# A change to a kernel

A Trainium2 kernel in raw Bass. Each change is traced through the code before it is run; then its result is given, and at the end why.

## The inputs

From the reference program:

~~~python
D_MODEL = 1024
BATCH = 1
SEQ = 512
DEPTH = 1
DEC_BATCH = 8
DEC_SEQ = 1
PAST_LEN = 4096
PAGE_SIZE = 128
HEAD_SIZE = 64
C_RWKV = D_MODEL // 2
N_RWKV_HEADS = C_RWKV // HEAD_SIZE
D_DECAY_LORA = 64
D_ICLR_LORA = 64
D_GATE_LORA = 128
GN_EPS = 64e-5
C_CONV = D_MODEL // 2
CONV_WIDTH = 31
N_MEM = 256
N_XHEADS = 4
XHEAD_DIM = D_MODEL // N_XHEADS
D_FF = -(-8 * D_MODEL // (3 * 256)) * 256
W_RWKV = 3 * C_RWKV + D_DECAY_LORA + D_ICLR_LORA + D_GATE_LORA
W_IN = W_RWKV + 2 * C_CONV + 2 * D_MODEL
NORM_EPS = 1e-6
LN_EPS = 1e-5
kernel_name = "rwkv7_conformer_gated_hybrid_step"
~~~

The reference program's inputs, by name, type and shape:

~~~text
x_prompt: float32 [1, 512, 1024]
x_sample: float32 [8, 1, 1024]
mem_prompt: float32 [1, 256, 1024]
state_rwkv: float32 [1, 8, 8, 64, 64]
state_shift: float32 [1, 8, 1792]
state_conv: float32 [1, 8, 30, 512]
cache_mem_k: float32 [1, 8, 256, 4, 256]
cache_mem_v: float32 [1, 8, 256, 4, 256]
w_in: float32 [1, 1024, 4864]
tshift_mu: float32 [1, 1792]
decay_w0: float32 [1, 512]
decay_w2: float32 [1, 64, 512]
iclr_a0: float32 [1, 512]
iclr_a2: float32 [1, 64, 512]
gate_g2: float32 [1, 128, 512]
k_k: float32 [1, 512]
k_a: float32 [1, 512]
r_k: float32 [1, 8, 64]
lnx_g: float32 [1, 512]
lnx_b: float32 [1, 512]
w_out_rwkv: float32 [1, 512, 1024]
glu_b: float32 [1, 1024]
conv_w: float32 [1, 31, 512]
conv_b: float32 [1, 512]
conv_ln_g: float32 [1, 512]
conv_ln_b: float32 [1, 512]
w_pw: float32 [1, 512, 1024]
b_pw: float32 [1, 1024]
merge_gate_b: float32 [1, 2048]
w_out: float32 [1, 1024, 1024]
g_mix_pre: float32 [1, 1024]
g_mix_post: float32 [1, 1024]
g_mem: float32 [1, 1024]
w_q: float32 [1, 1024, 1024]
w_k: float32 [1, 1024, 1024]
w_v: float32 [1, 1024, 1024]
w_o_x: float32 [1, 1024, 1024]
g_x_pre: float32 [1, 1024]
g_x_post: float32 [1, 1024]
g_ffn_pre: float32 [1, 1024]
g_ffn_post: float32 [1, 1024]
w_gate_up: float32 [1, 1024, 5632]
w_down: float32 [1, 2816, 1024]
~~~

## The kernel

This version passes the check below. Parts that the changes do not touch are left out, as marked.

~~~python
import concourse.bass as bass
from concourse import mybir
F32 = mybir.dt.float32
F32R = mybir.dt.float32r
ALU = mybir.AluOpType
ACT = mybir.ActivationFunctionType
AX = mybir.AxisListType
P = 128
D = 1024
KT = D // P
T = 512
B = 8
NT = T + B
# ... lines 14 to 21 left out
MEM = 256
CACHE_SLOTS = 11
XH, XHD = 4, D // 4
# ... lines 25 to 38 left out
B_MIX = 54
B_OUT = 70
B_Q = 78
B_O = 86
B_UP = 94
B_DOWN = 138
N_BLOCKS = B_DOWN + 3 * KT
DOWN_KT = (8, 8, 6)
# ... lines 47 to 56 stand in the diff
    return B_Q // 2 + sum(n % 2 == m % 2 for n in Q_ORDER[:Q_ORDER.index(m)])
def piece_no(t, m, h):
    if t == 0:
        return m + 6 if h else m
    return N_PIECES[1] + ((m + 6 if m < 2 else m + 8) if h else (m if m < 6 else m + 2))
RAW_SLOTS = 4
STEP_ENGINES = [("gram_b", "v"), ("gram_k", "v"), ("gram_a", "v"), ("tok_kv", "a"), ("tok_b", "a"), ("akv", "a"),
# ... lines 64 to 78 left out
def hybrid_step_kernel(nc, A, O):
# ... lines 80 to 83 left out
    cursor = [(nc.sbuf_base + 63) // 64 * 64]
    def buf(name, shape, dt=F32):
        size = 4
        for n in shape[1:]:
            size *= n
        t = nc.alloc_sbuf_tensor_at(name, shape, dt, offset=cursor[0])
        cursor[0] += (size + 31) // 32 * 32
        assert cursor[0] <= nc.sbuf_usable_end, (name, cursor[0])
        return t
    ident = buf("ident", [P, P])
# ... lines 94 to 104 left out
    w_raw = buf("w_raw", [P, RAW_SLOTS, KT, P])
    w_hi = buf("w_hi", [P, 2, KT, P], F32R)
    w_lo = buf("w_lo", [P, 2, KT, P], F32R)
    h_hi = buf("h_hi", [P, KT, NT], F32R)
    h_lo = buf("h_lo", [P, KT, NT], F32R)
# ... lines 110 to 121 left out
    pair_base = cursor[0]
# ... lines 123 to 152 left out
    cursor[0] = shared
# ... lines 154 to 161 left out
    cursor[0] = pair_base
    gate_b = buf("gate_b", [P, KT, NT])
    kt = buf("kt", [P, KT, MEM])
    v_tok = buf("v_tok", [P, 2, D])
# ... lines 166 to 179 left out
    k_base = cursor[0]
    v_fm = buf("v_fm", [P, KT, MEM])
    cursor[0] = k_base
    k_tok = buf("k_tok", [P, 2, D])
    cursor[0] = pair_base + 4 * KT * NT
    mem_tok = buf("mem_tok", [P, 2, D])
    mem_fm = buf("mem_fm", [P, KT, MEM])
    vt = buf("vt", [B, 6, C])
    win_rows = buf("win_rows", [120, 2, C])
    cursor[0] = shared
    x_res = buf("x_res", [P, KT, NT])
    y_buf = buf("y_buf", [P, KT, NT])
    sq_acc = buf("sq_acc", [P, NT])
    sq_tmp = buf("sq_tmp", [P, 2, NT])
    stream_end = cursor[0]
    sc = buf("sc", [P, 2, B * XH])
    prob_s = buf("prob_s", [B * XH // 2, MEM])
    prob_c = buf("prob_c", [P, 2, B * XH])
    stat = buf("stat", [P, 2, 16])
    stat_s = buf("stat_s", [B * XH // 2, 2, 2])
# ... lines 200 to 212 stand in the diff
    wy_hi = buf("wy_hi", [P, 2, KT, P], F32R)
    wy_lo = buf("wy_lo", [P, 2, KT, P], F32R)
    assert cursor[0] <= attn_base + 4 * D * 9
    cursor[0] = pair_base
    wx_hi = buf("wx_hi", [P, 2, KT, P], F32R)
    wx_lo = buf("wx_lo", [P, 2, KT, P], F32R)
    assert cursor[0] <= pair_base + 4 * KT * NT
    cursor[0] = pair_base + 4 * KT * NT
    wz_hi = buf("wz_hi", [P, 2, KT, P], F32R)
    wz_lo = buf("wz_lo", [P, 2, KT, P], F32R)
    assert cursor[0] == attn_base
    cursor[0] = attn_base
# ... lines 225 to 228 left out
    cursor[0] = stream_end
    f_hi = buf("f_hi", [P, FT, NT], F32R)
    assert cursor[0] <= attn_base
    cursor[0] = attn_base
# ... lines 233 to 235 left out
    cursor[0] = stream_end
    y_tok = buf("y_tok", [P, T // P, D])
    ys_tok = buf("ys_tok", [B, D])
    ps = nc.alloc_psum_tensor("ps", [P, 8, 512], F32)
    def sem(name):
        return nc.alloc_semaphore(name)
    w_landed = [sem(f"w_landed{i}") for i in range(RAW_SLOTS)]
    w_hi_ready, w_lo_ready, block_done = sem("w_hi_ready"), sem("w_lo_ready"), sem("block_done")
    out_taken = [sem("out_taken0"), sem("out_taken1")]
# ... lines 245 to 253 left out
    norm_scaled, norm_hi, norm_lo = sem("norm_scaled"), sem("norm_hi"), sem("norm_lo")
    class Norm:
        squares, stats, rsqrt, scaled, hi, lo = (norm_squares, norm_stats, norm_rsqrt, norm_scaled, norm_hi, norm_lo)
# ... lines 257 to 261 left out
    def link_a(ins, n=1):
# ... lines 263 to 265 left out
    def link_v(ins):
        ins.then_inc(dve_chain, 1)
        counts["v"] += 1
        nc.vector.wait_ge(dve_chain, counts["v"])
# ... lines 270 to 275 left out
    def prm_col(name, i):
        at = 0
        for n, rows in VECTORS:
            if n == name:
                return prm[:, 1, at + i:at + i + 1]
            at += rows
    def mu_col(tile):
        return prm[:, 2, tile:tile + 1]
    def two(ap):
        return ap.rearrange("p (a b) -> p a b", a=2)
# ... lines 286 to 308 stand in the diff
        for k in ks:
            if k == 0:
                pe.wait_ge(w_lo_ready, b + 1)
                if taken is not None:
                    pe.wait_ge(*taken)
            if x_ready is not None:
                pe.wait_ge(x_ready[0], x_ready[1] + k + 1)
            for n, (w, x) in enumerate(((hi, x_hi), (hi, x_lo), (lo, x_hi))):
                mm = nc.tensor.matmul(ps[:, 2 * (b % 2) + h, 0:TOK_N[t][h]], w[:, k, :], x[:, k, TOK[t][h]],
                                      start=(k == 0 and n == 0), stop=(k == KT - 1 and n == 2))
        if ks[-1] == KT - 1:
            mm.then_inc(block_done if h else a_done, 1)
    def dense(pe, b, s, x_hi, x_lo, kts=KT, k0=0, x0=0, width=HALF, parts=2, first=True, last=True,
              taken=None, x_ready=None, more=0):
        hi, lo = weights(b)
        pe.wait_ge(w_lo_ready, b + 1 + more)
        if taken is not None:
            pe.wait_ge(out_taken[s], taken)
        for k in range(k0, k0 + kts):
            if x_ready is not None:
                pe.wait_ge(x_ready[0], x_ready[1] + k + 1)
            for n, (w, x) in enumerate(((hi, x_hi), (hi, x_lo), (lo, x_hi))):
# ... lines 331 to 335 left out
        if k0 + kts == block_kts(b):
            mm.then_inc(block_done, 1)
    def wide_rows(slot):
        return slot.rearrange("p k c -> p (k c)").rearrange("p (k c) -> p k c", k=2)
    def dense_values(pe, a, u):
        b = B_V + 4 * a + u
        pe.wait_ge(w_lo_ready, b + 1)
# ... lines 343 to 350 left out
        mm.then_inc(block_done, 1)
# ... lines 352 to 355 left out
    def split_hi(b, more=0, more4=0):
        nc.scalar.wait_ge(w_landed[b % RAW_SLOTS], 16 * (b // RAW_SLOTS + 1) + 16 * more4)
        if freed(b) is not None:
            nc.scalar.wait_ge(block_done, freed(b) + more)
        kts = block_kts(b)
        nc.scalar.activation(weights(b)[0][:, 0:kts], w_raw[:, b % RAW_SLOTS, 0:kts], ACT.Copy).then_inc(w_hi_ready, 1)
# ... lines 362 to 371 left out
    def act_rsqrt(norm, out, src, eps_col):
        log_exp_table()
        nc.scalar.wait_ge(norm.stats, norm.turn + 1)
        link_a(nc.scalar.activation(out, src, ACT.Ln, bias=eps_col))
        nc.scalar.activation(out, out, ACT.Exp, scale=-0.5).then_inc(norm.rsqrt, 1)
    def act_split(norm, src, hi, tiles=KT):
        for k in range(tiles):
            nc.scalar.wait_ge(norm.scaled, norm.tiles + k + 1)
            nc.scalar.activation(hi[:, k], src[:, k], ACT.Copy).then_inc(norm.hi, 1)
    def dve_scale_split(norm, x, scale, gain, tmp, lo, hi, tiles=KT):
        nc.vector.wait_ge(norm.rsqrt, norm.turn + 1)
        for k in range(tiles + 1):
# ... lines 384 to 386 left out
            if k:
                nc.vector.wait_ge(norm.hi, norm.split + k)
                nc.vector.tensor_tensor(lo[:, k - 1], tmp[:, k - 1], hi[:, k - 1].bitcast(F32), ALU.subtract
                                        ).then_inc(norm.lo, 1)
# ... lines 391 to 404 left out
    class Post:
        squares, added, stats, rsqrt, x_ready = post_squares, post_added, post_stats_mm, post_rsqrt, post_x_ready
# ... lines 407 to 409 left out
        def wait_x(self, engine, k):
            if k % 2:
                engine.wait_ge(self.x_ready, self.odds + k // 2 + 1)
# ... lines 413 to 416 left out
    attn_exp, attn_max, conv_hi, conv_lo = sem("attn_exp"), sem("attn_max"), sem("conv_hi"), sem("conv_lo")
# ... lines 418 to 423 left out
    merged, mixed_hi, mixed_lo, o_hi = sem("merged"), sem("mixed_hi"), sem("mixed_lo"), sem("o_hi")
    o_lo, o_kept, o_turned, prob_ready = sem("o_lo"), sem("o_kept"), sem("o_turned"), sem("prob_ready")
    prob_s_ready, prob_s_turned, prob_t_ready, prob_turned = sem("prob_s_ready"), sem("prob_s_turned"), sem("prob_t_ready"), sem("prob_turned")
    prob_z_ready, q_stored, q_taken, q_turned = sem("prob_z_ready"), sem("q_stored"), sem("q_taken"), sem("q_turned")
# ... lines 428 to 437 left out
    cache_landed = [sem(f"cache_landed{i}") for i in range(CACHE_SLOTS)]
# ... lines 439 to 442 left out
    with nc.Block() as block:
        @block.sync
        def _(sp):
            def load(b, src, more=0, kts=KT):
                if not (isinstance(b, int) and b < RAW_SLOTS):
                    sp.wait_ge(w_lo_ready, b - RAW_SLOTS + 1 + more)
                sp.dma_start(w_raw[:, b % RAW_SLOTS, 0:kts], src).then_inc(w_landed[b % RAW_SLOTS], 16)
            def load_parameters():
                at = 0
                for name, rows in VECTORS:
# ... lines 453 to 455 left out
                    sp.dma_start(p_rows[at:at + rows, 1, :], src).then_inc(prm_landed, 16)
# ... lines 457 to 474 left out
            for a in range(2):
                for u in range(4):
                    b = B_V + 4 * a + u
                    sp.wait_ge(w_lo_ready, b - RAW_SLOTS + 1)
                    sp.dma_start(wide_rows(w_raw[:, b % RAW_SLOTS]),
                                 weight_view("w_v")[:, 2 * u:2 * u + 2, 512 * a:512 * (a + 1)]
                                 ).then_inc(w_landed[b % RAW_SLOTS], 16)
# ... lines 482 to 485 left out
                         more=4 * i, kts=KT // 2)
            for m in range(KT):
                load(B_OUT + m, weight_view("w_out")[:, :, P * m:P * m + P])
            def load_cache(t):
                name, j = ("cache_mem_k", t) if t < 2 * B else ("cache_mem_v", t - 2 * B)
                if t == 0:
# ... lines 492 to 498 stand in the diff
                        sp.wait_ge(k_used, old + 1)
                    else:
                        sp.wait_ge(v_used, old - 2 * B + 1)
                src = A[name][0][j // 2].rearrange("(m p) h d -> m p (h d)", p=P)[j % 2]
# ... lines 503 to 514 stand in the diff
            t = CACHE_SLOTS
            for b in range(B):
                if b >= 2:
                    sp.wait_ge(k_used, 2 * (b - 1))
                sp.dma_start(q_bc[:, b % 2], q_scratch[b].partition_broadcast(P)).then_inc(q_landed[b % 2], 16)
                if b == 1:
                    for m in range(4, 6):
                        load(B_O + m, weight_view("w_o_x")[:, :, P * m:P * m + P])
                while t < 4 * B and t - CACHE_SLOTS < 2 * (b - 1):
                    load_cache(t)
                    t += 1
            while t < 4 * B:
                load_cache(t)
                t += 1
            for m in range(6, KT):
                load(B_O + m, weight_view("w_o_x")[:, :, P * m:P * m + P])
# ... lines 531 to 538 left out
            for u in range(8):
                col = FF * (u % 2) + P * (u // 2)
                load(B_UP + u, weight_view("w_gate_up")[:, :, col:col + P])
# ... lines 542 to 560 left out
        def _(pool):
            pool.memset(ident[:], 0.0).then_inc(ident_made, 1)
# ... lines 563 to 590 left out
            def split_lo(b, more=0):
                pool.wait_ge(w_hi_ready, b + 1 + more)
                kts = block_kts(b)
                hi, lo = weights(b)
                pool.tensor_tensor(lo[:, 0:kts], w_raw[:, b % RAW_SLOTS, 0:kts], hi[:, 0:kts].bitcast(F32),
                                   ALU.subtract).then_inc(w_lo_ready, 1)
            pool.wait_ge(consts_made, N_CONSTS)
            split_lo(0)
            split_lo(1)
            def split_lows(b0, end):
                with pool.Fori(0, (end - b0) // RAW_SLOTS) as i:
                    for u in range(RAW_SLOTS):
                        split_lo(b0 + u, more=RAW_SLOTS * i)
                for b in range(end - (end - b0) % RAW_SLOTS, end):
                    split_lo(b)
            def add_branch(post):
                for k in range(0, KT, 2):
                    pool.wait_ge(branch_scaled, post.odds + k // 2 + 1)
# ... lines 609 to 615 stand in the diff
                split_lo(b)
            add_branch(p_ffn)
        @block.tensor
        def _(pe):
            tr = nc.tensor.transpose
            def turn_rows(rows, extra, bank_of, landed, waits, done):
                for j in range(KT + 1):
# ... lines 623 to 625 left out
                    if j < KT:
                        for t in range(T // P):
                            mm = tr(ps[:, bank_of(j), P * t:P * t + P], rows[:, t, P * j:P * j + P], ident[:, :])
                    else:
                        for k in range(KT):
                            mm = tr(ps[:, bank_of(j), B * k:B * k + B], extra[:, P * k:P * k + P], ident[0:B, 0:B])
# ... lines 632 to 639 left out
            for j, n in enumerate((TAPS * NP, P, N_SHIFT)):
                mm = tr(ps[:, 2, P * j:P * j + n], p_rows[0:n, j, :], ident[0:n, 0:n])
# ... lines 642 to 661 left out
            def small(out, lhsT, rhs, start=True, stop=True):
                return nc.tensor.matmul(out, lhsT, rhs, start=start, stop=stop)
# ... lines 664 to 947 left out
            def half_sum(t, h):
# ... lines 949 to 951 left out
                small(ps[:, 6, 0:TOK_N[t][h]], model_mean[:, :], sq_acc[:, TOK[t][h]]).then_inc(post_stats_mm, 1)
            def half_next(t, h):
                q = 2 * t + h
                if h:
                    pe.wait_ge(norm_lo, KT * (q + 2))
# ... lines 957 to 960 left out
            every = range(KT)
            def rest_b(t, b0, free):
                for m in range(2, KT):
                    b = b0 + m
                    taken = (out_taken[b % 2], b // 2)
# ... lines 966 to 974 left out
            def next_a(t, b0, taken):
                for m in range(6):
# ... lines 977 to 979 left out
                    if m == 3:
                        piece(pe, b, 0, h_hi, h_lo, range(2), taken=taken(m))
                        half_next(t, 1)
                        piece(pe, b, 0, h_hi, h_lo, range(2, KT))
                    else:
                        piece(pe, b, 0, h_hi, h_lo, every, taken=taken(m),
                              x_ready=(norm_lo, KT * (2 * t + 2)) if m == 0 else None)
            def next_b(t, b0):
                for m in range(6):
                    b = b0 + m
                    piece(pe, b, 1, h_hi, h_lo, every, taken=(out_taken[b % 2], b // 2),
                          x_ready=(norm_lo, KT * (2 * t + 3)) if m == 0 else None)
            for m in range(2):
                b = B_OUT + m
                dense(pe, b, b % 2, h_hi, h_lo, taken=b // 2, x_ready=(mixed_lo, 0) if m == 0 else None)
            for m in range(2, KT):
                b = B_OUT + m
                piece(pe, b, 0, h_hi, h_lo, every, taken=(out_taken[b % 2], b // 2) if m < 4 else (a_taken, m - 3))
                if m == 3:
                    pe.wait_ge(k_tok_ready, 1)
                    turn_rows(x_tok2, xs_tok2, lambda j: 4 + j % 4, x2_landed, x_waits(x2_taken_a, x2_taken_v),
                              x2_turned)
            def x2_done():
                pe.wait_ge(x2_taken_a, KT // 2 + 1)
# ... lines 1004 to 1013 stand in the diff
                for k in range(KT):
                    mm = tr(ps[0:B, 6 + k // 4, P * (k % 4):P * (k % 4) + P], y_buf[:, k, 0:B], ident[:, :])
                mm.then_inc(q_turned, 1)
            def scores(h):
                if h == 1:
                    pe.wait_ge(q_taken, 1)
                if h >= 2:
                    pe.wait_ge(attn_exp, 4 * (h - 1))
                for t in range(T // P):
                    for d in range(2):
                        mm = small(ps[:, 4 + 2 * (h % 2) + t // 2, MEM * (t % 2):MEM * (t % 2 + 1)],
                                   y_buf[:, 2 * h + d, B + P * t:B + P * t + P], kt[:, 2 * h + d, :],
                                   start=(d == 0), stop=(d == 1))
                    mm.then_inc(score_mm, 1)
            def turn_probs(h):
                pe.wait_ge(prob_ready, h + 1)
                if h:
# ... lines 1031 to 1058 stand in the diff
                for b in range(B // 2 * g, B // 2 * (g + 1)):
                    for m in range(2):
                        t = 2 * B + 2 * b + m
                        pe.wait_ge(cache_landed[t % CACHE_SLOTS], 16 * (t // CACHE_SLOTS + 1))
                        for h in range(XH):
                            mm = small(ps[32 * h:32 * h + 1, 4 + b // 2, XHD * (b % 2):XHD * (b % 2 + 1)],
                                       prob_c[:, m, XH * b + h:XH * b + h + 1],
                                       cache[:, t % CACHE_SLOTS, XHD * h:XHD * (h + 1)], start=(m == 0), stop=(m == 1))
                        mm.then_inc(v_used, 1)
            def turn_outputs(g):
                pe.wait_ge(o_kept, g + 1)
                for b in range(B // 2):
                    for d in range(2):
                        at = XHD * (b % 2) + P * d
# ... lines 1073 to 1086 stand in the diff
            pe.wait_ge(out_taken[0], B_O // 2)
            pe.wait_ge(out_taken[1], B_O // 2)
            turn_probs(0)
            scores(2)
            weigh(0)
            turn_probs(1)
            scores(3)
# ... lines 1094 to 1100 left out
            def o_piece(m, h, ks=every, x_ready=None):
                b = B_O + m
                taken = (out_taken[b % 2], b // 2) if h else (a_taken, 11 + m) if m >= 2 else None
                piece(pe, b, h, h_hi, h_lo, ks, taken=taken)
            for h in range(XH):
                pe.wait_ge(o_lo, h + 1)
                o_piece(0, 0, ks=range(2 * h, 2 * h + 2))
# ... lines 1108 to 1118 left out
            pe.wait_ge(o_lo, XH + 1)
# ... lines 1120 to 1132 left out
            rest_b(1, B_O, lambda: pe.wait_ge(state_taken, 1))
# ... lines 1134 to 1163 left out
        def _(act):
# ... lines 1165 to 1178 left out
            go(x_stat[:, :], x_stat[:, :], ACT.Exp, scale=-0.5).then_inc(x_rsqrt, 1)
            split_hi(0)
            act.wait_ge(prm_ready, 1)
            for k in range(KT):
# ... lines 1183 to 1188 left out
                go(h_hi[:, k], h_fm[:, k], ACT.Copy).then_inc(n_mix.hi, 1)
                if k == 1:
                    split_hi(1)
            act.wait_ge(n_mix.lo, n_mix.split + KT)
# ... lines 1193 to 1197 left out
            def tile_out(b, j, tile):
                act.wait_ge(block_done, b + 1)
# ... lines 1200 to 1211 left out
            def gate_out(b, dst, col):
                act.wait_ge(block_done, b + 1)
                go(two(dst), out_view(b % 2), ACT.Sigmoid, bias=col).then_inc(out_taken[b % 2], 1)
# ... lines 1215 to 1239 left out
            def decays(p):
# ... lines 1241 to 1243 left out
                go(two(sig[:, :]), ps[:, 6:8, 0:HALF], ACT.Sigmoid, bias=prm_col("decay_w0", p)).then_inc(lora_taken, 1)
                act.wait_ge(lora_mm, 5 * p + 2)
                go(two(iclr[:, :]), ps[:, 6:8, 0:HALF], ACT.Sigmoid, bias=prm_col("iclr_a0", p)).then_inc(lora_taken, 1)
            def key_squares_and_gate(p):
                act.wait_ge(xs_ready, p + 1)
                go(tmp1[:, :], xs[:, 1], ACT.Square, scale=prm_col("k_k", p)).then_inc(kk_squares, 1)
# ... lines 1250 to 1257 left out
            def exponentials(p):
                act.wait_ge(kk_max, p + 1)
                link_a(go(kkn[:, :], kkn[:, :], ACT.Ln, scale=LN_SCALE))
                go(kkn[:, :], kkn[:, :], ACT.Exp, scale=-0.5, bias=eps[:, 3:4]).then_inc(kk_rsqrt, 1)
# ... lines 1262 to 1265 left out
                go(cum[:, :], cum[:, :], ACT.Exp, scale=-DECAY).then_inc(decays_ready, 1)
# ... lines 1267 to 1354 left out
            def key_out(m):
                b = B_K + m
                act.wait_ge(block_done, b + 1)
                go(kt[:, m], ps[:, 2 * (b % 2), 0:MEM], ACT.Copy).then_inc(out_taken[b % 2], 1)
# ... lines 1359 to 1370 left out
            act.wait_ge(n_mem.lo, n_mem.split + KT)
            link_a(go(two(rs[:, :]), ps[:, 6:8, 0:HALF], ACT.Ln, bias=eps[:, 2:3]))
            go(rs[:, :], rs[:, :], ACT.Exp, scale=-0.5).then_inc(ln_rsqrt, 1)
            key_out(3)
            split_hi(B_K + 5)
            for c in range(NP):
                act.wait_ge(conv_scaled, c + 1)
                go(conv_y[:, c], conv_y[:, c], ACT.Silu, bias=prm_col("conv_ln_b", c)).then_inc(conv_silu, 1)
            act.wait_ge(conv_silu, NP)
            for c in range(NP):
                go(h_hi[:, c], conv_y[:, c], ACT.Copy).then_inc(conv_hi, 1)
# ... lines 1382 to 1384 left out
            def gn_root(j):
# ... lines 1386 to 1389 left out
                go(ln_buf(j), ln_buf(j), ACT.Exp, scale=-0.5).then_inc(gn_rsqrt, 1)
# ... lines 1391 to 1407 left out
            for j in range(NP):
                act.wait_ge(rwkv_made, j + 1)
                go(h_hi[:, NP + j], y_fm[:, j], ACT.Copy).then_inc(rwkv_hi, 1)
            for m in range(KT):
                b = B_V + m
                split_hi(b + 1)
                if m % 4 == 3:
                    act.wait_ge(block_done, b + 1)
# ... lines 1416 to 1419 left out
            act.wait_ge(n_mem.lo, n_mem.split + KT)
# ... lines 1421 to 1437 left out
            act.dma_start(o_memv[0, 0].rearrange("(m p) h d -> p m (h d)", p=P), v_tok[:, :, :]).then_inc(mem_stored, 16)
            act.wait_ge(block_done, B_OUT)
            act.wait_ge(merged, KT)
            go(h_hi[:, :, 0:B], gate_b[:, :, T:NT], ACT.Copy).then_inc(mixed_hi, 1)
            for m in range(KT):
                go(h_hi[:, m, B:NT], gate_b[:, m, 0:T], ACT.Copy).then_inc(mixed_hi, 1)
            act.wait_ge(mixed_lo, KT)
            def post_square(post, o, done, m):
                act.wait_ge(block_done, done)
# ... lines 1447 to 1451 left out
            def branch_piece(t, b, m, h):
                n = piece_no(t, m, h)
                act.wait_ge(*((a_done, 13 + m if t else m - 1) if h == 0 else (block_done, b + 1)))
                if n >= 2:
                    act.wait_ge(post_added, n - 1)
                if h is None:
                    go(two(sq_tmp[:, n % 2]), out_view(b % 2), ACT.Square).then_inc(post_squares, 1)
                    go(two(y_buf[:, m]), out_view(b % 2), ACT.Copy).then_inc(out_taken[b % 2], 1)
                else:
                    go(sq_tmp[:, n % 2, TOK[t][h]], half_view(b, h), ACT.Square).then_inc(post_squares, 1)
                    go(y_buf[:, m, TOK[t][h]], half_view(b, h), ACT.Copy).then_inc(out_taken[b % 2] if h else a_taken, 1)
            def half_root(q):
# ... lines 1464 to 1466 left out
                go(mean, mean, ACT.Exp, scale=-0.5).then_inc(post_rsqrt, 1)
            def next_root(q):
# ... lines 1469 to 1471 left out
                go(mean, mean, ACT.Exp, scale=-0.5).then_inc(norm_rsqrt, 1)
            def next_squares(q, ks):
                for k in ks:
                    act.wait_ge(post_x_ready, KT * q + k + 1)
                    go(y_buf[:, k, TOK[q // 2][q % 2]], x_res[:, k, TOK[q // 2][q % 2]], ACT.Square).then_inc(norm_squares, 1)
            def next_highs(q, ks):
                for k in ks:
                    act.wait_ge(norm_scaled, KT * (q + 1) + k + 1)
                    go(h_hi[:, k, TOK[q // 2][q % 2]], ps[:, 4 + k % 2, 0:TOK_N[q // 2][q % 2]], ACT.Copy).then_inc(norm_hi, 1)
            def query_out(m, h):
                b = B_Q + m
                act.wait_ge(*((a_done, 6 + m + 1) if h == 0 else (block_done, finished(b))))
                if h is None:
                    go(two(y_buf[:, m]), out_view(b % 2), ACT.Copy).then_inc(out_taken[b % 2], 1)
                else:
                    go(y_buf[:, m, TOK[0][h]], half_view(b, h), ACT.Copy).then_inc(out_taken[b % 2] if h else a_taken, 1)
# ... lines 1488 to 1529 left out
            half_b_beside_norms(0, B_OUT, B_Q)
            half_root(1)
            next_squares(1, range(0, 1))
            query_out(0, 0)
            next_squares(1, range(1, 4))
            query_out(1, 0)
            next_squares(1, range(4, 7))
            query_out(2, 0)
            next_squares(1, range(7, 8))
            split_hi(B_Q + 5)
            next_root(1)
            next_highs(1, range(0, 2))
            query_out(3, 0)
            next_highs(1, range(2, 5))
            query_out(4, 0)
            next_highs(1, range(5, 8))
# ... lines 1546 to 1556 stand in the diff
                if h:
                    act.wait_ge(weighed, h)
# ... lines 1559 to 1587 stand in the diff
            exps(2)
            take_prob_t(1)
            exps(3)
            o_high(1)
            take_prob_t(2)
            sample_exps(0)
            o_high(2)
# ... lines 1595 to 1605 stand in the diff
            keep_outputs(0)
            branch_piece(1, B_O + 3, 3, 0)
            branch_piece(1, B_O + 4, 4, 0)
            keep_outputs(1)
            act.wait_ge(o_turned, 2)
            turned = ps[:, 4:8, :].rearrange("p n (b d c) -> p (n b) d c", b=2, d=2)
            for d in range(2):
                ins = go(h_hi[:, d:KT:2, 0:B], turned[:, :, d, ::32].rearrange("p b h -> p h b"), ACT.Copy)
            ins.then_inc(o_hi, 1)
            branch_piece(1, B_O + 5, 5, 0)
            branch_piece(1, B_O, 0, 1)
            split_hi(B_O + 6)
# ... lines 1618 to 1620 left out
            branch_piece(1, B_O + 1, 1, 1)
            split_hi(B_O + 7)
# ... lines 1623 to 1627 left out
            branch_piece(1, B_O + 6, 6, 0)
            branch_piece(1, B_O + 7, 7, 0)
            half_b_beside_norms(1, B_O, B_UP)
            def silu_table():
                nc.scalar.preload_act_table(ACT.Silu)
            def gate_piece(j, h):
# ... lines 1634 to 1639 left out
                else:
                    if j:
                        act.wait_ge(out_taken[1], B_UP // 2 + j)
                    act.wait_ge(block_done, b + 1)
# ... lines 1644 to 1647 left out
            def f_high(j):
                act.wait_ge(out_taken[1], B_UP // 2 + j + 1)
# ... lines 1650 to 1696 left out
        def _(dve):
            V = nc.vector
            stt, tt, ts = V.scalar_tensor_tensor, V.tensor_tensor, V.tensor_scalar
            V.memset(x_stat[:, :], 1.0).then_inc(x_squared, 1)
            dve.wait_ge(x_rsqrt, 1)
            for t in range(T // P):
                ts(x_tok[:, t], x_tok[:, t], x_stat[:, t:t + 1], None, ALU.mult).then_inc(x_scaled, 1)
            ts(xs_tok[:, :], xs_tok[:, :], x_stat[0:B, T // P:T // P + 1], None, ALU.mult).then_inc(x_scaled, 1)
# ... lines 1705 to 1713 left out
            for k in range(KT + 1):
# ... lines 1715 to 1718 left out
                if k:
                    dve.wait_ge(n_mix.hi, k)
                    tt(h_lo[:, k - 1], h_fm[:, k - 1], h_hi[:, k - 1].bitcast(F32), ALU.subtract).then_inc(n_mix.lo, 1)
            dve.wait_ge(n_mix.lo, n_mix.split + KT)
# ... lines 1723 to 1785 left out
            def sum_decays(p):
                dve.wait_ge(lora_taken, 3 * p + 1)
                link_v(V.tensor_tensor_scan(cum[:, :], scan_mask[:, :], sig[:, 0:T], 0.0, ALU.mult, ALU.add))
                tt(sig[:, 0:T], cum[:, :], sig[:, 0:T], ALU.subtract).then_inc(cum_ready, 1)
# ... lines 1790 to 1795 left out
            def key_norm(p):
                dve.wait_ge(lora_mm, 5 * p + 4)
                ts(two(kkn[:, :]), ps[:, 6:8, 0:HALF], 1e-24, None, ALU.max).then_inc(kk_max, 1)
# ... lines 1799 to 1820 left out
            def glu_rows(p):
                b0 = first_block(p)
                dve.wait_ge(block_done, b0 + 2)
# ... lines 1824 to 1911 left out
            for c in range(NP):
                tt(two(conv_y[:, c]), two(conv_y[:, c]), ps[:, 4:6, 0:HALF], ALU.subtract).then_inc(ln_centred, 1)
# ... lines 1914 to 1918 left out
            for c in range(NP):
                dve.wait_ge(conv_hi, c + 1)
                tt(h_lo[:, c], conv_y[:, c], h_hi[:, c].bitcast(F32), ALU.subtract).then_inc(conv_lo, 1)
# ... lines 1922 to 1944 left out
            for j in range(NP):
                dve.wait_ge(rwkv_hi, j + 1)
                tt(h_lo[:, NP + j], y_fm[:, j], h_hi[:, NP + j].bitcast(F32), ALU.subtract).then_inc(rwkv_lo, 1)
# ... lines 1948 to 1953 left out
            with dve.Fori(0, KT // 2) as i:
                for j in range(2):
                    ga = gate_a[:, bass.ds(2 * i + j, 1)].rearrange("p o (a b) -> p (o a) b", a=2)
                    gb = gate_b[:, bass.ds(2 * i + j, 1)].rearrange("p o (a b) -> p (o a) b", a=2)
                    m_no, taken = B_MIX + 2 * j, B_MIX // 2 + j + 1
                    dve.wait_ge(block_done, m_no + 1 + 4 * i)
                    stt(gb, out_view(0), prm[:, 1, bass.ds(2 * i + (b_pw0 + j), 1)], gb, ALU.add, ALU.mult
                        ).then_inc(out_taken[0], 1)
                    dve.wait_ge(block_done, m_no + 2 + 4 * i)
                    tt(ga, out_view(1), ga, ALU.mult).then_inc(out_taken[1], 1)
                    dve.wait_ge(out_taken[0], taken + 2 * i)
                    dve.wait_ge(out_taken[1], taken + 2 * i)
# ... lines 1966 to 1969 left out
            for m in range(KT):
                dve.wait_ge(mixed_hi, m + 2)
                tt(h_lo[:, m, B:NT], gate_b[:, m, 0:T], h_hi[:, m, B:NT].bitcast(F32), ALU.subtract).then_inc(mixed_lo, 1)
            def post_take(post, o, m):
                dve.wait_ge(post.squares, post.tiles + m + 1)
                V.tensor_copy(two(y_buf[:, m]), out_view(o % 2)).then_inc(out_taken[o % 2], 1)
# ... lines 1976 to 1981 left out
            def post_add(post, gain):
                dve.wait_ge(post.rsqrt, post.turn + 1)
                dve.wait_ge(out_taken[0], post.taken)
                dve.wait_ge(out_taken[1], post.taken)
                for k in range(KT):
                    scaled = stt(y_buf[:, k], y_buf[:, k], prm_col(gain, k), rs[:, :], ALU.mult, ALU.mult)
                    if k % 2:
                        link_v(scaled)
                        tt(x_res[:, k], x_res[:, k], y_buf[:, k], ALU.add).then_inc(post.x_ready, 1)
# ... lines 1991 to 2016 left out
            def next_split(q, ks, gain):
# ... lines 2018 to 2021 left out
                for k0 in ks[::2]:
                    for k in (k0, k0 + 1):
                        if k >= 2:
                            dve.wait_ge(norm_lo, KT * (q + 2) + k - 1)
                        stt(ps[:, 4 + k % 2, 0:width], x_res[:, k, cols], prm_col(gain, k), ps[:, 7, 0:width],
                            ALU.mult, ALU.mult).then_inc(norm_scaled, 1)
                    for k in (k0, k0 + 1):
                        dve.wait_ge(norm_hi, KT * (q + 2) + k + 1)
                        tt(h_lo[:, k, cols], ps[:, 4 + k % 2, 0:width], h_hi[:, k, cols].bitcast(F32),
                           ALU.subtract).then_inc(norm_lo, 1)
# ... lines 2032 to 2041 left out
            def halves_beside(t, post_gain, pre_gain, b_next):
# ... lines 2043 to 2058 left out
                dve.wait_ge(norm_lo, KT * (q + 3))
            halves_beside(0, "g_mix_post", "g_x_pre", B_Q)
            half_add(1, range(KT), "g_mix_post")
            next_split(1, range(KT), "g_x_pre")
            def head_max(h):
                for t in range(0, T // P, 2):
                    dve.wait_ge(score_mm, 4 * h + t + 2)
                    ins = V.tensor_reduce(stat[:, 0, 4 * h + t:4 * h + t + 2],
                                          ps[:, 4 + 2 * (h % 2) + t // 2, :].rearrange("p (t m) -> p t m", m=MEM),
                                          AX.X, ALU.max, negate=True)
                link_v(ins)
                ts(stat[:, 0, 4 * h:4 * h + 4], stat[:, 0, 4 * h:4 * h + 4], XHD ** -0.5, None, ALU.mult
                   ).then_inc(attn_max, 1)
            def head_norm(h):
# ... lines 2073 to 2083 stand in the diff
                for m in range(2):
                    t = 2 * b + m
                    dve.wait_ge(cache_landed[t % CACHE_SLOTS], 16 * (t // CACHE_SLOTS + 1))
                    for h in range(XH):
                        keys = cache[:, t % CACHE_SLOTS, XHD * h:XHD * (h + 1)]
                        ins = V.tensor_tensor_reduce(keys, keys, q_bc[:, b % 2, XHD * h:XHD * (h + 1)], 1.0, 0.0,
# ... lines 2090 to 2098 stand in the diff
                link_v(V.reciprocal(stat_s[:, g, 1:2], stat_s[:, g, 1:2]))
                ts(prob_s[:, :], prob_s[:, :], stat_s[:, g, 1:2], None, ALU.mult).then_inc(prob_s_ready, 1)
# ... lines 2101 to 2107 stand in the diff
            sample_scores(1)
            head_max(1)
# ... lines 2110 to 2115 stand in the diff
            head_norm(2)
            o_low(1)
            head_norm(3)
# ... lines 2119 to 2131 stand in the diff
            sample_norm(1)
            sample_columns(1)
            piece_add(1, 3, 0)
            piece_add(1, 4, 0)
            dve.wait_ge(o_hi, XH + 1)
            turned = ps[:, 4:8, :].rearrange("p n (b d c) -> p (n b) d c", b=2, d=2)
            for d in range(2):
                ins = tt(h_lo[:, d:KT:2, 0:B], turned[:, :, d, ::32].rearrange("p b h -> p h b"),
                         h_hi[:, d:KT:2, 0:B].bitcast(F32), ALU.subtract)
            ins.then_inc(o_lo, 1)
# ... lines 2142 to 2146 left out
            halves_beside(1, "g_x_post", "g_ffn_pre", B_UP)
            def up_piece(j, h):
                b = B_UP + 2 * j + 1
# ... lines 2150 to 2152 left out
                else:
                    dve.wait_ge(block_done, b + 1)
                    dve.wait_ge(out_taken[0], B_UP // 2 + j + 1)
                tt(y_buf[:, j, TOK[1][h]], ps[:, 2 + h, 0:TOK_N[1][h]], silu[:, TOK[1][h]], ALU.mult
                   ).then_inc(out_taken[1] if h else up_taken, 1)
            def f_low(j):
                dve.wait_ge(out_taken[1], B_UP // 2 + j + 1)
                dve.wait_ge(f_hi_ready, j + 1)
                tt(f_lo[:, j], y_buf[:, j], f_hi[:, j].bitcast(F32), ALU.subtract).then_inc(f_lo_ready, 1)
# ... lines 2162 to 2171 left out
            def up_block(j, more=0):
                b = B_UP + 2 * j + 1
                dve.wait_ge(block_done, b + 1 + 2 * more)
                dve.wait_ge(out_taken[0], B_UP // 2 + j + 1 + more)
                dve.wait_ge(f_lo_ready, j + more)
                tt(two(f_tmp[:, j % 2]), out_view(1), two(silu[:, :]), ALU.mult).then_inc(out_taken[1], 1)
                dve.wait_ge(out_taken[1], B_UP // 2 + j + 1 + more)
                dve.wait_ge(f_hi_ready, j + 1 + more)
                at = bass.ds(j + more, 1) if not isinstance(more, int) else slice(j, j + 1)
                tt(f_lo[:, at].rearrange("p o n -> p (o n)"), f_tmp[:, j % 2],
                   f_hi[:, at].rearrange("p o n -> p (o n)").bitcast(F32), ALU.subtract).then_inc(f_lo_ready, 1)
# ... lines 2183 to 2211 left out
~~~

## The check

Each version is built for the chip and then run in the instruction-level simulator with its race detector on. The run must end, and the outputs must be finite and agree with the reference within bounds. A version can fail by a data race, a semaphore race, a deadlock, NaN or inf, wrong values, a read of memory that it has not written, or a refusal by the build. The simulator fills memory that was never written with NaN and refuses most reads of bytes that still belong to an earlier tile.

## Change 1, to the kernel above

~~~diff
--- before.py
+++ after.py
@@ -47,10 +47,10 @@
 TOK_S = B + T // 2
 TOK = ((slice(0, TOK_S), slice(TOK_S, NT)), (slice(TOK_S, NT), slice(0, TOK_S)))
 TOK_N = ((TOK_S, NT - TOK_S), (NT - TOK_S, TOK_S))
-B_SKEW = (B_OUT + 2, B_O + 2)
-B_PLAIN = (B_O, B_UP + 8)
+B_SKEW = (B_OUT + 2, B_O)
+B_PLAIN = B_UP + 8
 N_PIECES = (0, 14, 30)
-Q_ORDER = (0, 1, 2, 6, 7, 3, 4, 5)
+Q_ORDER = (2, 3, 0, 1, 6, 7, 4, 5)
 def finished(b):
     return B_Q + Q_ORDER.index(b - B_Q) + 1 if B_Q <= b < B_O else b + 1
 def query_taken(m):
@@ -200,13 +200,12 @@
     q_tok = buf("q_tok", [B, D])
     cursor[0] -= 4 * D
     o_rows = buf("o_rows", [P, 2, B // 2 * XHD])
+    cursor[0] -= 4 * B // 2 * XHD
+    prob_t = buf("prob_t", [P, 2, T])
     assert cursor[0] <= small_base
     cursor[0] = attn_base
     cache = buf("cache", [P, CACHE_SLOTS, D])
     q_bc = buf("q_bc", [P, 2, D])
-    cursor[0] = pair_base
-    prob = buf("prob", [P, 2, 4, MEM])
-    prob_t = buf("prob_t", [P, 2, T])
     cursor[0] = attn_base
     x_tok2 = buf("x_tok2", [P, T // P, D])
     xs_tok2 = buf("xs_tok2", [B, D])
@@ -286,23 +285,31 @@
     def out_view(s):
         return ps[:, 2 * s:2 * s + 2, 0:HALF]
     def weights(b):
-        for t in range(2):
-            if B_SKEW[t] <= b < B_PLAIN[t]:
-                n = (b - B_SKEW[t]) % 6
-                hi, lo = ((wx_hi, wx_lo), ((wy_hi, wy_lo), (wz_hi, wz_lo))[t], (w_hi, w_lo))[n // 2]
-                return hi[:, n % 2], lo[:, n % 2]
+        if B_SKEW[0] <= b < B_PLAIN:
+            if b < B_O - 2:
+                n, slots = (b - B_SKEW[0]) % 6, ((wy_hi, wy_lo), (wx_hi, wx_lo), (w_hi, w_lo))
+            elif b < B_O:
+                n, slots = b % 2, ((wx_hi, wx_lo),)
+            else:
+                n, slots = (b - B_O) % 6, ((wx_hi, wx_lo), (w_hi, w_lo), (wz_hi, wz_lo))
+            hi, lo = slots[n // 2]
+            return hi[:, n % 2], lo[:, n % 2]
         return w_hi[:, b % 2], w_lo[:, b % 2]
     def freed(b):
-        if b < 2:
+        if b < 2 or B_SKEW[0] <= b < B_SKEW[0] + 4 or B_O + 4 <= b < B_O + 6:
             return None
-        for t in range(2):
-            if B_SKEW[t] <= b < B_SKEW[t] + 4:
-                return None
-            if B_SKEW[t] <= b < B_PLAIN[t]:
-                return b - 5
-            if t == 1 and B_PLAIN[t] <= b < B_PLAIN[t] + 2:
-                return b - 3
+        if B_O - 2 <= b < B_O:
+            return finished(b - 4)
+        if B_O <= b < B_O + 2:
+            return finished(b - 2)
+        if B_O + 2 <= b < B_O + 4:
+            return finished(b - 6)
+        if B_SKEW[0] <= b < B_PLAIN:
+            return b - 5
         return b - 1
+    def probs(h):
+        rows = y_buf[:, 2 * h:2 * h + 2].rearrange("p k n -> p (k n)")[:, 0:T // P * MEM]
+        return rows.rearrange("p (t m) -> p t m", m=MEM)
     def piece(pe, b, h, x_hi, x_lo, ks, x_ready=None, taken=None):
         hi, lo = weights(b)
         t = int(b >= B_O)
@@ -492,7 +499,7 @@
                     sp.wait_ge(x2_turned, 9)
                     sp.wait_ge(mem_stored, 32)
                 if t == 5:
-                    sp.wait_ge(block_done, finished(B_Q + 3))
+                    sp.wait_ge(block_done, finished(B_Q + 1))
                 if t >= CACHE_SLOTS:
                     old = t - CACHE_SLOTS
                     if old < 2 * B:
@@ -503,12 +510,10 @@
                 sp.dma_start(cache[:, t % CACHE_SLOTS], src).then_inc(cache_landed[t % CACHE_SLOTS], 16)
             for m in range(KT):
                 load(B_Q + m, weight_view("w_q")[:, :, P * m:P * m + P])
-            for t in range(5):
+            for t in (0, 1, 2, 3, 4, 9, 10, 5, 6, 7, 8):
                 load_cache(t)
             for m in range(4):
                 load(B_O + m, weight_view("w_o_x")[:, :, P * m:P * m + P])
-            for t in range(5, CACHE_SLOTS):
-                load_cache(t)
             sp.wait_ge(q_taken, 1)
             sp.dma_start(q_scratch, q_tok[:, :]).then_inc(q_stored, 16)
             sp.wait_ge(q_stored, 16)
@@ -609,7 +614,9 @@
                     pool.tensor_tensor(x_res[:, k], x_res[:, k], y_buf[:, k], ALU.add).then_inc(x_even_ready, 1)
             split_lows(2, B_MIX)
             split_lows(B_MIX, B_OUT)
-            for b in range(B_OUT, B_UP + 8):
+            for b in range(B_OUT, B_O + 3):
+                split_lo(b)
+            for b in range(B_O + 6, B_UP + 8):
                 split_lo(b)
             split_lows(B_UP + 8, B_DOWN - 2)
             for b in range(B_DOWN - 2, N_BLOCKS):
@@ -1004,10 +1011,10 @@
                 pe.wait_ge(x2_taken_v, KT // 2)
             rest_b(0, B_OUT, x2_done)
             next_a(0, B_Q, lambda m: (a_taken, m + 5))
-            def query_half(m):
+            def query_half(m, ks=range(KT)):
                 b = B_Q + m
-                piece(pe, b, 1, h_hi, h_lo, every, taken=(out_taken[b % 2], query_taken(m)),
-                      x_ready=(norm_lo, KT * 3) if m == 0 else None)
+                piece(pe, b, 1, h_hi, h_lo, ks, taken=(out_taken[b % 2], query_taken(m)),
+                      x_ready=(norm_lo, KT * 3) if m == Q_ORDER[0] else None)
             def turn_queries():
                 pe.wait_ge(out_taken[0], query_taken(6) + 1)
                 pe.wait_ge(out_taken[1], query_taken(7) + 1)
@@ -1031,28 +1038,30 @@
                     pe.wait_ge(prob_t_ready, h)
                 for t in range(T // P):
                     for m in range(2):
-                        mm = tr(ps[:, m, P * t:P * t + P], prob[:, h % 2, t, P * m:P * m + P], ident[:, :])
+                        mm = tr(ps[:, m, P * t:P * t + P], probs(h)[:, t, P * m:P * m + P], ident[:, :])
                 mm.then_inc(prob_turned, 1)
             def weigh(h):
                 pe.wait_ge(prob_t_ready, h + 1)
-                if h:
-                    pe.wait_ge(o_lo, h)
+                if h in (1, 3):
+                    pe.wait_ge(o_lo, (h + 1) // 2)
+                if h == 2:
+                    pe.wait_ge(attn_exp, 4 * 3)
                 for d in range(2):
                     for m in range(2):
-                        mm = small(ps[:, 2 + d, :], v_tok[:, m, XHD * h + P * d:XHD * h + P * d + P], prob_t[:, m, :],
+                        mm = small(ps[:, (4 if h == 2 else 2) + d, :], v_tok[:, m, XHD * h + P * d:XHD * h + P * d + P], prob_t[:, m, :],
                                    start=(m == 0), stop=(m == 1))
                 mm.then_inc(weighed, 1)
             half = B * XH // 2
             def turn_sample_scores(g):
                 pe.wait_ge(k_used, B * (g + 1))
-                pe.wait_ge(attn_exp, 4 * (3 + g))
+                pe.wait_ge(attn_exp, 4 * XH)
                 for m in range(2):
-                    mm = tr(ps[0:half, 4 + 2 * g, P * m:P * m + P], sc[:, m, half * g:half * (g + 1)], ident[:, :])
+                    mm = tr(ps[0:half, 6, P * m:P * m + P], sc[:, m, half * g:half * (g + 1)], ident[:, :])
                 mm.then_inc(sc_turned, 1)
             def turn_sample_probs(g):
                 pe.wait_ge(prob_s_ready, g + 1)
                 for m in range(2):
-                    mm = tr(ps[:, 5 + 2 * g, half * m:half * (m + 1)], prob_s[:, P * m:P * m + P], ident[0:half, 0:half])
+                    mm = tr(ps[:, 7, half * m:half * (m + 1)], prob_s[:, P * m:P * m + P], ident[0:half, 0:half])
                 mm.then_inc(prob_s_turned, 1)
             def sample_values(g):
                 pe.wait_ge(prob_z_ready, g + 1)
@@ -1073,14 +1082,14 @@
                         mm = tr(ps[:, 4 + 2 * g + b // 2, at:at + P], o_rows[:, g, XHD * b + P * d:XHD * b + P * (d + 1)],
                                 ident[:, :])
                 mm.then_inc(o_turned, 1)
-            for m in range(3):
+            for m in Q_ORDER[:4]:
                 query_half(m)
             for m in range(6, KT):
                 b = B_Q + m
                 dense(pe, b, b % 2, h_hi, h_lo, taken=query_taken(m))
-            query_half(3)
+            query_half(4, range(3))
             turn_queries()
-            query_half(4)
+            query_half(4, range(3, KT))
             scores(0)
             query_half(5)
             scores(1)
@@ -1546,11 +1555,9 @@
             query_out(5, 0)
             def exps(h):
                 act.wait_ge(attn_max, h + 1)
-                if h >= 2:
-                    act.wait_ge(prob_turned, h - 1)
                 for t in range(T // P):
                     j = 4 * h + t
-                    go(prob[:, h % 2, t], ps[:, 4 + 2 * (h % 2) + t // 2, MEM * (t % 2):MEM * (t % 2 + 1)], ACT.Exp,
+                    go(probs(h)[:, t], ps[:, 4 + 2 * (h % 2) + t // 2, MEM * (t % 2):MEM * (t % 2 + 1)], ACT.Exp,
                        scale=XHD ** -0.5, bias=stat[:, 0, j:j + 1], accum_out=stat[:, 1, j:j + 1]).then_inc(attn_exp, 1)
             def take_prob_t(h):
                 act.wait_ge(prob_turned, h + 1)
@@ -1559,29 +1566,32 @@
                 go(prob_t[:, :, :], ps[:, 0:2, :], ACT.Copy).then_inc(prob_t_ready, 1)
             def o_high(h):
                 act.wait_ge(weighed, h + 1)
-                go(h_hi[:, 2 * h:2 * h + 2, B:NT], ps[:, 2:4, :], ACT.Copy).then_inc(o_hi, 1)
+                go(h_hi[:, 2 * h:2 * h + 2, B:NT], ps[:, 4:6, :] if h == 2 else ps[:, 2:4, :], ACT.Copy).then_inc(o_hi, 1)
             def sample_exps(g):
                 act.wait_ge(attn_max, XH + g + 1)
-                go(prob_s[:, :], ps[0:B * XH // 2, 4 + 2 * g, 0:MEM], ACT.Exp, scale=XHD ** -0.5, bias=stat_s[:, g, 0:1],
+                go(prob_s[:, :], ps[0:B * XH // 2, 6, 0:MEM], ACT.Exp, scale=XHD ** -0.5, bias=stat_s[:, g, 0:1],
                    accum_out=stat_s[:, g, 1:2]).then_inc(attn_exp, 1)
             def keep_outputs(g):
                 act.wait_ge(v_used, B * (g + 1))
                 go(o_rows[:, g].rearrange("p (a n) -> p a n", a=2), ps[:, 4 + 2 * g:6 + 2 * g, :], ACT.Copy
                    ).then_inc(o_kept, 1)
-            for m in range(3):
-                query_out(m, 1)
-                if m < 2:
-                    split_hi(B_Q + 6 + m)
+            query_out(2, 1)
+            split_hi(B_Q + 6)
+            query_out(3, 1)
+            split_hi(B_Q + 7)
+            query_out(0, 1)
+            query_out(1, 1)
             query_out(6, None)
+            split_hi(B_O)
             query_out(7, None)
-            query_out(3, 1)
             act.wait_ge(q_turned, 1)
             go(q_tok[:, :], ps[0:B, 6:8, :].rearrange("p a n -> p (a n)"), ACT.Copy).then_inc(q_taken, 1)
+            split_hi(B_O + 1)
             query_out(4, 1)
-            split_hi(B_O)
+            split_hi(B_O + 2)
             exps(0)
             query_out(5, 1)
-            split_hi(B_O + 1)
+            split_hi(B_O + 3)
             take_prob_t(0)
             exps(1)
             o_high(0)
@@ -1595,11 +1605,9 @@
             take_prob_t(3)
             o_high(3)
             act.wait_ge(mem_stored, 32)
-            split_hi(B_O + 2)
-            split_hi(B_O + 3)
             split_hi(B_O + 4)
+            split_hi(B_O + 5)
             branch_piece(1, B_O, 0, 0)
-            split_hi(B_O + 5)
             branch_piece(1, B_O + 1, 1, 0)
             branch_piece(1, B_O + 2, 2, 0)
             sample_exps(1)
@@ -2073,11 +2081,11 @@
                 dve.wait_ge(attn_exp, 4 * h + 4)
                 link_v(V.reciprocal(stat[:, 1, 4 * h:4 * h + 4], stat[:, 1, 4 * h:4 * h + 4]))
                 for t in range(T // P):
-                    ins = ts(prob[:, h % 2, t], prob[:, h % 2, t], stat[:, 1, 4 * h + t:4 * h + t + 1], None, ALU.mult)
+                    ins = ts(probs(h)[:, t], probs(h)[:, t], stat[:, 1, 4 * h + t:4 * h + t + 1], None, ALU.mult)
                 ins.then_inc(prob_ready, 1)
             def o_low(h):
                 dve.wait_ge(o_hi, h + 1)
-                tt(h_lo[:, 2 * h:2 * h + 2, B:NT], ps[:, 2:4, :], h_hi[:, 2 * h:2 * h + 2, B:NT].bitcast(F32), ALU.subtract
+                tt(h_lo[:, 2 * h:2 * h + 2, B:NT], ps[:, 4:6, :] if h == 2 else ps[:, 2:4, :], h_hi[:, 2 * h:2 * h + 2, B:NT].bitcast(F32), ALU.subtract
                    ).then_inc(o_lo, 1)
             def sample_scores(b):
                 dve.wait_ge(q_landed[b % 2], 16 * (b // 2 + 1))
@@ -2090,9 +2098,14 @@
                                                      ALU.mult, ALU.add, sc[:, m, XH * b + h:XH * b + h + 1])
                     ins.then_inc(k_used, 1)
             half = B * XH // 2
+            def split_lo(b):
+                dve.wait_ge(w_hi_ready, b + 1)
+                dve.wait_ge(w_lo_ready, b)
+                hi, lo = weights(b)
+                tt(lo[:, :], w_raw[:, b % RAW_SLOTS], hi[:, :].bitcast(F32), ALU.subtract).then_inc(w_lo_ready, 1)
             def sample_max(g):
                 dve.wait_ge(sc_turned, g + 1)
-                link_v(V.tensor_reduce(stat_s[:, g, 0:1], ps[0:half, 4 + 2 * g, 0:MEM], AX.X, ALU.max, negate=True))
+                link_v(V.tensor_reduce(stat_s[:, g, 0:1], ps[0:half, 6, 0:MEM], AX.X, ALU.max, negate=True))
                 ts(stat_s[:, g, 0:1], stat_s[:, g, 0:1], XHD ** -0.5, None, ALU.mult).then_inc(attn_max, 1)
             def sample_norm(g):
                 dve.wait_ge(attn_exp, 4 * XH + g + 1)
@@ -2101,7 +2114,7 @@
             def sample_columns(g):
                 dve.wait_ge(prob_s_turned, g + 1)
                 V.tensor_copy(prob_c[:, :, half * g:half * (g + 1)],
-                              ps[:, 5 + 2 * g, 0:2 * half].rearrange("p (m n) -> p m n", m=2)).then_inc(prob_z_ready, 1)
+                              ps[:, 7, 0:2 * half].rearrange("p (m n) -> p m n", m=2)).then_inc(prob_z_ready, 1)
             head_max(0)
             sample_scores(0)
             head_norm(0)
@@ -2110,6 +2123,7 @@
             sample_scores(2)
             head_norm(1)
             head_max(2)
+            split_lo(B_O + 3)
             o_low(0)
             sample_scores(3)
             head_max(3)
@@ -2119,13 +2133,15 @@
             sample_max(0)
             sample_scores(4)
             sample_norm(0)
-            o_low(2)
             sample_scores(5)
             sample_columns(0)
+            o_low(2)
+            sample_scores(6)
             o_low(3)
-            sample_scores(6)
+            split_lo(B_O + 4)
             piece_add(1, 0, 0)
             sample_scores(7)
+            split_lo(B_O + 5)
             piece_add(1, 1, 0)
             sample_max(1)
             piece_add(1, 2, 0)
~~~

### Trace

1. The hunks in order.
- Constants: `B_SKEW` = (72, 86), `B_PLAIN` = 102, `Q_ORDER` = (2,3,0,1,6,7,4,5).
- Buffers: `prob` goes; `prob_t` moves onto part of `o_rows`.
- `weights`, `freed`: new rotation of wx, wy, w, wz; `probs(h)` lives in `y_buf`.
- SP: the cache tile 5 wait changes; tiles 9 and 10 load earlier; four B_O loads come after the cache.
- Pool: skips `split_lo` for 89 to 91.
- PE: `query_half` in k ranges, new order; `weigh(2)` in banks 4,5; sample transposes in banks 6,7.
- ACT: exps, `o_high`, `sample_exps` follow; `split_hi` calls move.
- DVE: `probs`, `o_low`, new `split_lo` for 89, 90, 91; `o_low(2)` moves after `sample_columns(0)`.

2. Weight slots by hand. Blocks 72,73 wy; 74,75 wx; 76,77 w; 78,79 wy; 80,81 wx; 82,83 w; 84,85 wx; 86,87 wx; 88,89 w; 90,91 wz; 92,93 wx; 94,95 w; 96,97 wz; 102 is `w_hi[:, 0]`. `finished`: 80→79, 81→80, 78→81, 79→82, 84→83, 85→84, 82→85, 83→86. Then `freed(84)` = 79 (80 done), `freed(86)` = 83 (84 done), `freed(88)` = 85 (82 done), `freed(89)` = 86, `freed(92)` = 87 (86 done), `freed(94)` = 89 (88 done), `freed(102)` = 101 (100 done). `freed(76)` = 71 covers 70. Every reuse waits for its previous reader.

3. Unwaited first uses. wz begins at `pair_base + 4 * KT * NT`, exactly `kt` and `v_tok`. `split_hi(B_O + 4)` follows `o_high(3)` (weighed 4) and `mem_stored, 32`, so PE and the store DMAs have finished. wx lies over `gate_b`; its splits follow ACT's `mixed_lo, KT` as far as the printed order shows. wy is at attn_base+20480 to 36864 (x_tok2 16384, xs_tok2 4096 precede it), now used two blocks earlier. The early tenants at attn_base are left out.

4. Does a cache tile overwrite wy? Slots 5 to 8 are wy. Tile 5 waits `finished(B_Q + 1)` = 82, and 78 and 79 finish at 81 and 82. Closed. Slots 9,10 start at 36864, past wy; they load after tile 0's `x2_turned, 9` and `mem_stored, 32`, on the same queue.

5. Is `prob_t` clear of its neighbours? `4 * B // 2 * XHD` = 4096, and `o_rows` is 8192, so `prob_t` covers `o_rows[:, 1]`; `q_tok` covers `o_rows[:, 0]`. `keep_outputs(1)` writes there after ACT's `o_high(3)` has waited weighed 4. The allocation does not grow.

6. `probs(h)`: rows 2h and 2h+1 flatten to 1040 elements, 1024 used. `exps(h)` waits attn_max h+1, which follows score_mm 4h+4, so the queries of that head have been read. The decode columns 0:8 are read by `turn_queries`; ACT passed `q_turned` first. `branch_piece(1, B_O, 0, 0)` overwrites row 0 after `take_prob_t(3)` waited prob_turned 4. Each head has its own rows, so the removed `prob_turned` wait protects nothing now.

7. Query order. Even blocks take 39 (2), 40 (0), 41 (6), 42 (4). `dense(84)` waits out_taken[0] ≥ 41, reached by `query_out(0, 1)`. `query_half(4, range(3))` waits 42, so banks 0,1 have been emptied by `query_out(6, None)`. `turn_queries` waits 42 on both sides and writes banks 6,7; bank 1's open group is untouched by them, and the start flag falls only at k = 0. `x_ready` moved to m = 2, the first half run. `scores(0)` needs rows 0,1, taken at 41.

8. Deadlock among SP, ACT and PE? Tile 5 needs block_done 82, which needs no B_O weight. Then load 86 needs w_lo_ready 83, load 89 needs 86. ACT's `split_hi(B_O)` needs 83, after PE's dense(84); `split_hi(B_O + 1)` needs 84; `split_hi(B_O + 2)` needs 85, after `query_out(4, 1)`; `split_hi(B_O + 3)` needs 86. Each precedes its wait on PE.

9. Two engines increment `w_lo_ready`. Pool ends at 88 (value 89); DVE's `split_lo(89)` waits w_hi_ready 90 and `w_lo_ready` 89, then 90 and 91 take it to 92. Can Pool's `split_lo(92)` increment before that? It waits w_hi_ready 93; ACT's `split_hi(B_O + 6)` follows `branch_piece(1, B_O + 5, 5, 0)`, which waits a_done 18, and PE's piece of block 91 waited w_lo_ready 92. The chain orders the increments. Raw slots: load 93 waits 90, after DVE read slot 1. The operands are the ones Pool's form uses, all in SBUF.

10. Banks in the attention. `weigh(1)` waits o_lo 1, `weigh(3)` waits o_lo 2: banks 2,3 were emptied by `o_low(0)` and `o_low(1)`. `weigh(2)` waits attn_exp 12, so `exps(2)` has read 4,5. `turn_sample_scores(0)` uses bank 6 after attn_exp 16, so `exps(3)` is past. For g = 1, bank 6 was read by `sample_exps(0)` before `prob_s_ready`; bank 7 by `sample_columns(0)` before DVE's `sample_norm(1)`.

11. Can `sample_values(0)` write banks 4,5 while `o_low(2)` reads them? `sample_values` waits only `prob_z_ready` 1, and `sample_columns(0)` now precedes `o_low(2)`. The Trainium skill's PSUM page says two engines on one bank and quadrant at once raise a collision, so the order has to come from PE's place. The printed loop `pe.wait_ge(o_lo, h + 1)` for h to 3 covers `o_low(3)`, and so `o_low(2)`. A call after that loop is safe; the call itself is in left-out lines.

12. Converse question: does DVE wait in `sample_columns(0)` for a transpose PE issues only after o_lo 3? The old order already needed `prob_s_turned` before o_lo 4. Between `scores(3)` and `o_piece` seven lines are left out, and exactly seven calls remain to run there: weigh 1 to 3, turn_probs 2 and 3, and the two g = 0 sample transposes. `weigh(3)` no longer needs o_low(2), so that placement has no cycle. The actual text is left out.

13. DVE's other moves: `split_lo(89)` needs `split_hi(B_O + 3)`, ahead of `exps(1)`, with `head_max(2)` already issued. `sample_scores(6)` needs k_used 10 for its `q_bc`, met by `sample_scores(4)`. `split_lo(90)` needs w_hi_ready 91, given after `o_high(3)`.

14. Nothing printed fails. The riskiest new access is `o_low(2)` on banks 4,5 against `sample_values(0)`, closed by `pe.wait_ge(o_lo, h + 1)` if the hidden call follows it. The forecast is a pass, with residual doubt on the left-out PE lines and the early wy tenants.

Verdict before the run: it passes the check (chance of passing: 80 in 100).

### Result

The version passed the check. It also gave the right result on a Trainium2 chip.

## Why change 1 passed

A near version failed with a data race:

~~~text
RaceCondition: Single-core race (core 0)
READ(w_lo_63) without proper synchronization with prior op WRITE(w_lo_63) which is Pool instruction #119, but this READ is only synchronized with Pool instructions through #118.
Prior Instruction I-816 :  PL TensorTensor wait:S[w_hi_ready]>=89 out=[dt.float32r@w_lo_63_set:[[2048, 128], [1, 1024]]] in=[dt.float32@w_raw_61_set:[[4096, 128], [1, 1024]], dt.float32@w_hi_62_set:[[2048, 128], [1, 1024]]] op=AluOpType.subtract  update:S[w_lo_ready]++1
[cut]
~~~

From that version to this one:

~~~diff
--- before.py
+++ after.py
@@ -2101,4 +2101,5 @@
             def split_lo(b):
                 dve.wait_ge(w_hi_ready, b + 1)
+                dve.wait_ge(w_lo_ready, b)
                 hi, lo = weights(b)
                 tt(lo[:, :], w_raw[:, b % RAW_SLOTS], hi[:, :].bitcast(F32), ALU.subtract).then_inc(w_lo_ready, 1)
~~~

`w_lo_ready` is one counter that readers use as "blocks 0 to b are split": `piece` waits `pe.wait_ge(w_lo_ready, b + 1)` and `load` waits `b - RAW_SLOTS + 1`. That holds only if increments come in block order. The change gives blocks 89, 90 and 91 to the Vector engine while Pool keeps 88 and 92, so two queues raise one counter.

At the first handover `dve.wait_ge(w_lo_ready, b)` keeps the order: for block 89 it asks for 89, which includes Pool's increment for block 88. The near version lacks only that line. There, ACT's splits of 88 and 89 can both be finished while Pool still works on 88, so the Vector engine's increment can bring the count to 89.

The message fits. I-816 waits `S[w_hi_ready]>=89`, so it is `split_lo(88)`; it writes `w_lo`, the slot of block 88, and the read is ordered only through Pool #118. The reader is not named; likely it is the matmul of block 88.

At the second handover Pool's `split_lo(92)` needs ACT's split of 92. ACT issues it after `branch_piece(1, B_O + 5, 5, 0)`, whose matmul waited for `w_lo_ready` 92.

The rule, from the code and the message: a count short of the total of equal increments says who finished only if the increments it counts are ordered before the others.

The trace in hindsight. The forecast was right. Step 9 decided it: it took up the two engines on `w_lo_ready`, named the Vector engine's wait for 89, and followed the chain to Pool's block 92. It spent one clause on the first handover, the one the near version broke, and step 14 ranked the banks of `o_low(2)` as riskier. One clause is inexact: step 11 says `sample_values` waits only `prob_z_ready` 1, but its printed body also waits `cache_landed` for each tile. That does not change the finding, because the first tile's load needs only `k_used` 6, which comes before `o_low(2)`. 

Steps 11 and 12 rest on left-out PE lines: the place of `sample_values(0)` after the `o_lo` loop, and the seven calls assumed between `scores(3)` and `o_piece`. Step 3 leaves the early tenants under wy open, and step 10 leans on the PE call order for g = 1. The passing run and the right chip result settle these doubts for this version.

To carry over. When a change hands some steps of a counted sequence to a second engine that raises the same semaphore, check at each handover, in both directions, that the new producer cannot increment before the previous one has.
